# A change to a kernel

A Trainium2 kernel in Tile. Each change is traced through the code before it is run; then its result is given, and at the end why.

## The inputs

From the reference program:

~~~python
D_MODEL = 1024
BATCH = 1
SEQ = 2048
DEPTH = 1
GRID_W = 64
CTX_LEN = 256
D_MIX = D_MODEL
D_S5 = D_MIX // 2
S5_GROUP = 16
S5_GROUPS = D_S5 // S5_GROUP
S5_STATE = 64
D_LRU = D_MIX - D_S5
LRU_HEADS = 8
LRU_HEAD_DIM = D_LRU // LRU_HEADS
CONV_W = 4
CONV_LEFT = CONV_W // 2
LRU_C = 8.0
D_IN = D_S5 + 2 * D_LRU
D_FF = -(-(8 * D_MODEL) // (3 * 256)) * 256
N_DIR = 2
EPS = 1e-6
kernel_name = "hybrid_s5_rglru_dit_block"
_drawn_inputs = setup_inputs
def setup_inputs(seed: int = 0) -> dict:
    key = jax.random.key(seed)
    ks = jax.random.split(key, 32)
    f32 = jnp.float32
    def nrm(k, shape, scale):
        return scale * jax.random.normal(k, shape, f32)
    L, G, N, P = DEPTH, S5_GROUPS, S5_STATE, S5_GROUP
    n_idx = jnp.arange(N, dtype=f32)
    a_pow_c = jax.random.uniform(ks[24], (L, N_DIR, D_LRU), f32, 0.9, 0.999)
    a0 = a_pow_c ** (1.0 / LRU_C)
    return {
        "x": nrm(ks[0], (BATCH, SEQ, D_MODEL), 1.0),
        "c": nrm(ks[1], (BATCH, D_MODEL), 1.0),
        "ctx": nrm(ks[2], (BATCH, CTX_LEN, D_MODEL), 1.0),
        "c_ctx": nrm(ks[3], (D_MODEL,), 1.0),
        "w_ada": nrm(ks[4], (L, D_MODEL, 6 * D_MODEL), D_MODEL ** -0.5),
        "b_ada": nrm(ks[5], (L, 6 * D_MODEL), 0.02),
        "norm_gains": 1.0 + nrm(ks[6], (L, 4, D_MODEL), 0.05),
        "w_in": nrm(ks[7], (L, D_MODEL, D_IN), D_MODEL ** -0.5),
        "s5_a_re": -0.5 + nrm(ks[8], (L, N_DIR, G, N), 0.01),
        "s5_a_im": math.pi * n_idx + nrm(ks[9], (L, N_DIR, G, N), 0.01),
        "s5_log_dt": jax.random.uniform(ks[10], (L, N_DIR, G), f32, math.log(1e-3), math.log(1e-1)),
        "s5_b_re": nrm(ks[11], (L, N_DIR, G, N, P), (2 * P) ** -0.5),
        "s5_b_im": nrm(ks[12], (L, N_DIR, G, N, P), (2 * P) ** -0.5),
        "s5_c_re": nrm(ks[13], (L, N_DIR, G, P, N), (2 * N) ** -0.5),
        "s5_c_im": nrm(ks[14], (L, N_DIR, G, P, N), (2 * N) ** -0.5),
        "s5_d": nrm(ks[15], (L, D_S5), 1.0),
        "s5_w_glu": nrm(ks[16], (L, D_S5, D_S5), D_S5 ** -0.5),
        "s5_b_glu": nrm(ks[17], (L, D_S5), 0.01),
        "lru_conv_w": nrm(ks[18], (L, CONV_W, D_LRU), CONV_W ** -0.5),
        "lru_conv_b": nrm(ks[19], (L, D_LRU), 0.01),
        "lru_w_rg": nrm(ks[20], (L, N_DIR, LRU_HEADS, LRU_HEAD_DIM, LRU_HEAD_DIM), LRU_HEAD_DIM ** -0.5),
        "lru_b_rg": nrm(ks[21], (L, N_DIR, D_LRU), 0.01),
        "lru_w_ig": nrm(ks[22], (L, N_DIR, LRU_HEADS, LRU_HEAD_DIM, LRU_HEAD_DIM), LRU_HEAD_DIM ** -0.5),
        "lru_b_ig": nrm(ks[23], (L, N_DIR, D_LRU), 0.01),
        "lru_lambda": jnp.log(a0) - jnp.log1p(-a0),
        "w_out": nrm(ks[25], (L, D_MIX, D_MODEL), D_MIX ** -0.5),
        "w_ffn_in": nrm(ks[26], (L, D_MODEL, 2 * D_FF), D_MODEL ** -0.5),
        "w_ffn_out": nrm(ks[27], (L, D_FF, D_MODEL), D_FF ** -0.5),
    }
def setup_inputs(seed=0):
    import zlib
    import numpy as np
    out = dict(_drawn_inputs(seed))
    spreads = {}
    factors = {'ctx': 116.838,
     's5_a_re': 64.0,
     's5_a_im': 61.112,
     's5_log_dt': 64.0,
     's5_b_re': 64.0,
     's5_b_im': 64.0,
     's5_c_re': 64.0,
     's5_c_im': 64.0,
     's5_w_glu': 2.784,
     's5_b_glu': 200.0,
     'lru_conv_b': 5.479,
     'lru_b_rg': 64.0,
     'lru_b_ig': 42.917}
    for name, (base, spread) in spreads.items():
        noise = np.random.default_rng([zlib.crc32(name.encode()), seed]).standard_normal(out[name].shape)
        drawn = base * np.exp(spread * noise) if base else spread * noise
        out[name] = jnp.asarray(drawn.astype(out[name].dtype))
    for name, factor in factors.items():
        out[name] = (out[name] * factor).astype(out[name].dtype)
    return out
~~~

## The kernel

This version passes the check below. Parts that the changes do not touch are left out, as marked.

~~~python
import math
from contextlib import ExitStack
from itertools import cycle
import concourse.bass as bass
import concourse.tile as tile
from concourse import mybir
from concourse.masks import make_identity
F32 = mybir.dt.float32
F32R = mybir.dt.float32r
I32 = mybir.dt.int32
AF = mybir.ActivationFunctionType
ALU = mybir.AluOpType
MUL, ADD, SUB = ALU.mult, ALU.add, ALU.subtract
PSUM = bass.MemoryType.PSUM
DRAM = bass.MemoryType.DRAM
D = 1024
KT = 8
# ... lines 18 to 28 left out
NPAIR = 16
# ... lines 30 to 32 left out
C_C, C_BADA, C_G = 0, 16, 64
C_BGLU, C_CW, C_CB, C_BRG, C_BIG, C_LAM = 0, 4, 20, 24, 32, 40
XC = 2 + CTX + 3 + SEQ + 1
XO = XC - 3
LAT = CTX + 3
class Hybrid:
    def __init__(self, ctx, tc, A, out):
        self.ctx, self.tc, self.nc, self.A, self.out = ctx, tc, tc.nc, A, out
    def pool(self, es, name, bufs, side="left", **kw):
        kw["side"] = side
        return es.enter_context(self.tc.tile_pool(name=name, bufs=bufs, reuse_waits="tile", **kw))
# ... lines 44 to 50 left out
    def split(self, hi, lo, src, eng=None):
        self.hi(hi, src)
        self.lo(lo, src, hi, eng)
    def mm3(self, ps, wh, wl, xh, xl, first, last):
        mm = self.nc.tensor.matmul
        mm(ps, wh, xh, start=first, stop=False)
        mm(ps, wh, xl, start=False, stop=False)
        mm(ps, wl, xh, start=False, stop=last)
    def square(self, junk, x, ss):
        self.nc.scalar.activation(junk, x, AF.Square, scale=D ** -0.5, accum_out=ss)
# ... lines 61 to 76 left out
    def cmul(self, ore, oim, are, aim, bre, bim, t0, t1, eng=None):
        e = eng or self.nc.vector
        e.tensor_tensor(t0, are, bre, op=MUL)
        e.tensor_tensor(t1, aim, bim, op=MUL)
        e.tensor_tensor(ore, t0, t1, op=SUB)
        e.tensor_tensor(t0, are, bim, op=MUL)
        e.tensor_tensor(t1, aim, bre, op=MUL)
        e.tensor_tensor(oim, t0, t1, op=ADD)
    def run(self):
        nc, tc, ctx = self.nc, self.tc, self.ctx
        self.cp = cp = self.pool(ctx, "const", 1)
        self.dr = ctx.enter_context(tc.tile_pool(name="dram", bufs=1, space=DRAM))
        self.ident = cp.tile([128, 128], F32, name="ident")
        make_identity(nc, self.ident)
# ... lines 91 to 94 left out
        self.colsA = cp.tile([128, 96], F32, name="colsA")
        self.colsB = cp.tile([128, 48], F32, name="colsB")
        self.A1 = cp.tile([128, KT, 2], F32, name="A1")
        self.B1 = cp.tile([128, KT, 2], F32, name="B1")
        self.A2 = cp.tile([128, KT], F32, name="A2")
        self.B2 = cp.tile([128, KT], F32, name="B2")
        self.g1 = cp.tile([128, D], F32, name="g1")
        self.g2 = cp.tile([128, D], F32, name="g2")
        self.cs = cp.tile([128, KT, 2], F32, name="cs")
        d = self.dr
        self.HD = [d.tile([KT, 128, 512], F32, name=f"HD{n}") for n in range(4)]
        tl = lambda nm, n, sh: [d.tile(sh, F32, name=f"{nm}{i}") for i in range(n)]
        self.UD = tl("UD", 4, [128, T, NCOL])
        self.PKE = tl("PKE", NPAIR // 2, [2, 128, 512])
        self.PKC = tl("PKC", 4, [4, 128, 512])
        self.MD = tl("MD", 4, [4, 128, 256])
        self.TAB = tl("TAB", NPAIR, [128, 2, 2, NPOS])
# ... lines 112 to 114 left out
        self.YS5 = d.tile([128, 4, SEQ], F32, name="YS5")
        self.YLRU = d.tile([128, 4, SEQ], F32, name="YLRU")
        self.OSD = tl("OSD", 16, [128, D])
        self.X1D = tl("X1D", 16, [128, D])
        self.VD = [[d.tile([128, 4, 512], F32, name=f"V{h}{nm}") for nm in self.OPS] for h in range(2)]
        self.AD = {nm: [d.tile([128, SEQ // 2], F32, name=f"{nm}_{f}") for f in range(NFF // 2)] for nm in self.PRODUCTS}
        self.front()
        self.mix()
        self.mix2()
        self.mix3()
# ... lines 125 to 131 stand in the diff
    ENDS = (range(6), range(6, 8))
    def front(self):
        self.ies, self.ues = ExitStack(), ExitStack()
        self.wip = self.pool(self.ies, "winp", 1)
        self.wxp = self.pool(self.ies, "winx", 1)
        self.htp = self.pool(self.ies, "htp", 1)
# ... lines 138 to 152 stand in the diff
            for _ in prep:
                next(self.rest)
    def mix(self):
        def run(gen, fill, each=None):
            owed = 0.0
            for want in gen:
                if each:
                    next(each, None)
                owed += want
                while owed > 0:
                    owed -= next(fill, 1e9)
        aes, bes, self.wes = ExitStack(), ExitStack(), ExitStack()
        lru = self.lru(aes, bes)
        def first():
            yield from self.rest
            self.ies.close()
        with ExitStack() as es:
            ada = self.ada_s5(es)
            fill = first()
            for _ in range(self.AHEAD):
                next(fill)
            with self.tc.manual_schedule(engines={self.nc.tensor.engine}):
                run(self.s5_main(es), fill, ada)
            for g in (ada, fill):
                for _ in g:
                    pass
            next(lru)
        self.mm = (lru, aes, bes)
    def mix2(self):
# ... lines 182 to 185 left out
        with self.tc.manual_schedule(engines={nc.tensor.engine, nc.scalar.engine, nc.vector.engine}):
            for kind, n in lru:
                if not fill:
                    fill = self.lru_fill(self.fes)
                for _ in range(n):
                    next(fill[kind])
            for f in fill.values():
                for _ in f:
                    pass
            self.evict()
    def mix3(self):
        lru, aes, bes = self.mm
        aes.close()
# ... lines 199 to 222 stand in the diff
            (C_CW, 16, A["lru_conv_w"][0].rearrange("i (k p) -> (i k) p", p=128)),
            (C_CB, 4, A["lru_conv_b"][0].rearrange("(k p) -> k p", p=128)),
            (C_BRG, 8, A["lru_b_rg"][0].rearrange("i (k p) -> (i k) p", p=128)),
            (C_BIG, 8, A["lru_b_ig"][0].rearrange("i (k p) -> (i k) p", p=128)),
            (C_LAM, 8, A["lru_lambda"][0].rearrange("i (k p) -> (i k) p", p=128)),
        ):
            nc.sync.dma_start(rb[r0:r0 + n, :], src)
        yield
        pa = ps.tile([128, 512], F32, name="vr0")
        nc.tensor.transpose(pa[:, :96], ra, self.ident[:96, :96])
# ... lines 233 to 265 stand in the diff
            c0 = col0 + m * 128
            if place:
                wh, wl = (t.rearrange("p a (b f) -> p (a b) f", f=128) for t in place[m])
            else:
# ... lines 270 to 275 stand in the diff
    HT = 12
    def ht(self, i):
        return self.htp.tile([128, 2, 512], F32R, name=f"ht{i % self.HT}")
    def wx(self, i):
        return self.wxp.tile([128, 2, 512], F32R, name=f"wx{i}")
    def end_rest(self, n, m, pu, ut):
        nc = self.nc
        if m >= 4:
            nc.scalar.activation(ut, pu, AF.Gelu_apprx_tanh)
            nc.sync.dma_start(self.GGD[m - 4][:, (n - 1) * 512:n * 512], ut)
        elif n == 0:
            nc.scalar.activation(ut[:, :CTX].rearrange("p (j t) -> p t j", t=T),
                                 pu[:, :CTX].rearrange("p (t j) -> p t j", t=T), AF.Copy)
            nc.sync.dma_start(self.XRD[m][:, 0:CTX], ut[:, :CTX])
        else:
            for t in range(2):
                nc.scalar.activation(ut.rearrange("p (c t r) -> p t r c", c=8, t=2)[:, t],
                                     pu.rearrange("p (t r c) -> p t r c", t=2, c=8)[:, t], AF.Copy)
            dst = self.XRD[m][:, CTX:CTX + SEQ].rearrange("p (c x) -> p c x", c=8)
            nc.sync.dma_start(dst[:, :, (n - 1) * 64:n * 64], ut.rearrange("p (c x) -> p c x", c=8))
    def u_pass(self, es):
        nc, A = self.nc, self.A
        sp = self.pool(es, "us", 2)
        whole = lambda i: self.ht(i).bitcast(F32).rearrange("p a f -> p (a f)")
        def load(n):
            if n == 0:
                xt = [whole(8 + i) for i in range(2)]
                src = A["ctx"][0].rearrange("(j t) d -> t j d", t=T)
                for t in range(T):
                    nc.sync.dma_start(xt[t // 4][32 * (t % 4):32 * (t % 4) + 32, :], src[t])
                return [(xt[i], i * 128) for i in range(2)]
            tiles = []
            src = A["x"][0].rearrange("(b p t) d -> b p t d", b=2, t=T)
            for b in range(2):
                for i in range(2):
                    xt = xp.tile([128, D], F32, name="xt")
                    nc.sync.dma_start(xt, src[b, :, 2 * n - 2 + i, :])
                    tiles.append((xt, i * 256 + b * 128))
            return tiles
        def norm(tiles, junk):
            nt = len(tiles)
            ss = sp.tile([128, 4], F32, name="ss")
            rs = sp.tile([128, 4], F32, name="rs")
            for i, (x, _) in enumerate(tiles):
                self.square(junk, x, ss[:, i:i + 1])
            self.rstd(sp, rs[:, :nt], ss[:, :nt], nt, f"u{nt}")
            for i, (x, _) in enumerate(tiles):
                nc.scalar.activation(x, x, AF.Copy, scale=rs[:, i:i + 1])
        def turn(n, tiles, hts, ks):
            cond = 1 if n == 0 else 0
            ntok = 128 * len(tiles)
            for k in ks:
                pt = pst.tile([128, 512], F32, name="pt")
                for x, c0 in tiles:
                    nc.tensor.transpose(pt[:, c0:c0 + 128], x[:, k * 128:(k + 1) * 128], self.ident)
                ht = self.ht(8 * n + k)
                y = xp.tile([128, 512], F32, name="y", bufs=3)
                a, b = self.A1[:, k, cond:cond + 1], self.B1[:, k, cond:cond + 1]
                if k % 2:
                    nc.scalar.activation(y[:, :ntok], pt[:, :ntok], AF.Identity, scale=a, bias=b)
                else:
                    nc.vector.tensor_scalar(y[:, :ntok], pt[:, :ntok], a, b, op0=MUL, op1=ADD)
                self.hi(ht[:, 0, :ntok], y[:, :ntok])
                self.lo(ht[:, 1, :ntok], y[:, :ntok], ht[:, 0, :ntok])
                if n < 4:
                    nc.sync.dma_start(self.HD[n][k][:, :ntok], y[:, :ntok])
                hts.append(ht)
        def product(n, m, hts, after):
            ntok = 512 if n else CTX
            pu = psu.tile([128, 512], F32, name="pu")
            wh, wl = ws[m]
            for k in range(KT):
                self.mm3(pu[:, :ntok], wh[:, k, :], wl[:, k, :], hts[k][:, 0, :ntok], hts[k][:, 1, :ntok],
                         k == 0, k == KT - 1)
                after(m * KT + k)
            ut = sp.tile([128, 512], F32, name="ut")
            if m >= 4:
                self.end_rest(n, m - 4, pu, ut)
            elif n == 0:
                uv = ut[:, :CTX].rearrange("p (t j) -> p t j", t=T)
                nc.scalar.activation(uv[:, ::-1, :], pu[:, :CTX].rearrange("p (t j) -> p t j", t=T), AF.Copy)
                nc.sync.dma_start(self.UD[m][:, :, 0:NC_], uv)
                nc.sync.dma_start(self.UD[m][:, :, NPOS:NCOL], uv)
            else:
                uv = ut.rearrange("p (t j) -> p t j", t=2)
                nc.scalar.activation(uv[:, ::-1, :], pu.rearrange("p (t j) -> p t j", t=2), AF.Copy)
                s0 = T - 2 * n
# ... lines 363 to 385 stand in the diff
            for m in range(6):
                if (n, m) == (4, 2):
                    place = [(self.ht(40 + 2 * i), self.ht(41 + 2 * i)) for i in range(2)]
                    self.wrest = self.load_w_in(768, None, raw, place)
                product(n, m, hts, after)
                yield 5.2
            hts = nh or hts
        self.hts = hts
        self.wrest += self.load_w_in(1024, self.wip, raw)
        xes.close()
        es.close()
# ... lines 397 to 422 left out
    def s5_prep(self, es):
        nc, A, v = self.nc, self.A, self.nc.vector
        p = self.pool(es, "s5p", 1, side="right")
        st = self.pool(es, "s5st", 2, side="right")
        ps = self.pool(es, "s5pps", 2, side="right", space=PSUM)
        psk = self.pool(es, "s5psk", 1, side="right", space=PSUM)
        small = lambda nm: p.tile([128, 32], F32, name=nm)
        yield
        rows = st.tile([128, 512], F32, name="et")[:96, :128]
        ldt = p.tile([96, 2], F32, name="s5ldt")
        nc.gpsimd.dma_start(rows[0:32, :], A["s5_a_re"][0].rearrange("d (k g) n -> (d k) (g n)", g=2))
        nc.gpsimd.dma_start(rows[32:64, :], A["s5_a_im"][0].rearrange("d (k g) n -> (d k) (g n)", g=2))
        nc.gpsimd.dma_start(ldt[64:96, :], A["s5_log_dt"][0].rearrange("d (k g) -> (d k) g", g=2))
        v.tensor_copy(rows[64:96, :].rearrange("r (g n) -> r g n", g=2),
# ... lines 437 to 452 stand in the diff
            for d in range(2):
                nc.sync.dma_start(braw[:, c, d * 16:(d + 1) * 16, :],
                                    A[nm][0, d].rearrange("(k g) n q -> (g n) k q", g=2))
        HP = NPAIR // 4
        w = [p.tile([128, HP * 144], F32, name=f"s5w{i}") for i in range(4)]
        cts = []
        for c, nm in enumerate(("s5_c_re", "s5_c_im")):
            for d in range(2):
                cts.append((c, d, w[2 * c + d][:, :512].rearrange("p (b g n) -> p b g n", b=4, g=2)))
                for g in range(2):
                    nc.sync.dma_start(cts[-1][2][:, :, g, :], A[nm][0, d].rearrange("(b g) q n -> (g q) b n", g=8))
        yield
        dt, _ = self.exp(p, ld, "d", False)
        x, th, k, r = small("s5x"), small("s5th"), small("s5k"), small("s5r")
        v.tensor_tensor(x, are, dt, op=MUL)
# ... lines 468 to 490 left out
        while n < 8:
            bc = lambda c: pw[:, c, n, :].unsqueeze(1).to_broadcast([128, n, 32])
            self.cmul(pw[:, 0, n + 1:2 * n + 1, :], pw[:, 1, n + 1:2 * n + 1, :],
                      pw[:, 0, 1:n + 1, :], pw[:, 1, 1:n + 1, :], bc(0), bc(1), t0[:, :n, :], t1[:, :n, :])
# ... lines 495 to 500 left out
        v.tensor_tensor(a, are, are, op=MUL)
# ... lines 502 to 504 left out
        v.tensor_tensor(a, nr, are, op=MUL)
# ... lines 506 to 508 left out
        v.tensor_tensor(a, abim, are, op=MUL)
# ... lines 510 to 524 left out
        yield
        craw = p.tile([128, 2, 32, 16], F32, name="s5c")
        def turn_c(c, d, ct):
            pp = ps.tile([128, 512], F32, name="pp")
            for b in range(4):
                nc.tensor.transpose(pp[:, b * 128:(b + 1) * 128], ct[:, b].rearrange("p g n -> p (g n)"), self.ident)
            ppv = pp.rearrange("p (k g q) -> p k g q", g=2, q=16)
            for g in range(2):
                h = slice(g * 64, (g + 1) * 64)
                v.tensor_copy(craw[h, c, d * 16:(d + 1) * 16, :], ppv[h, :, g, :])
        for c, d, ct in cts:
            turn_c(c, d, ct)
        tables = self.s5_tables(p, st, fh, fl)
        bb = p.tile([128, 2, 32, 16], F32, name="s5bbar")
# ... lines 539 to 549 stand in the diff
        lag = None
        yield
        for k0 in range(0, NPAIR, HP):
            k4 = k0 // HP
            lhs = lhss[k4 % 2]
# ... lines 555 to 563 stand in the diff
                def cpow(n, b, sign):
                    out = p.tile([128, 2, HP, n, 16], F32, name=f"s5pow{n}")
                    x0 = w[0][:, :HP * n * 16].rearrange("p (k t q) -> p k t q", k=HP, t=n)
                    x1 = w[1][:, :HP * n * 16].rearrange("p (k t q) -> p k t q", k=HP, t=n)
                    y0 = w[2][:, :HP * n * 16].rearrange("p (k t q) -> p k t q", k=HP, t=n)
                    y1 = w[3][:, :HP * n * 16].rearrange("p (k t q) -> p k t q", k=HP, t=n)
                    sh = [128, HP, n, 16]
                    pq = pw[:, :, 0:n, ks]
                    if rev:
                        pq = pq[:, :, ::-1, :]
                    pc = lambda c: pq[:, c].rearrange("p t k -> p k t").unsqueeze(3).to_broadcast(sh)
                    bc = lambda c: b[:, c, ks].unsqueeze(2).to_broadcast(sh)
                    flat = lambda q: q.rearrange("p k t q -> p (k t q)")
                    v.tensor_tensor(x0, pc(0), bc(0), op=MUL)
                    v.tensor_tensor(x1, pc(1), bc(1), op=MUL)
                    nc.gpsimd.tensor_tensor(flat(out[:, 0]), flat(x0), flat(x1), op=SUB)
                    x0, x1 = y0, y1
                    v.tensor_tensor(x0, pc(0), bc(1), op=MUL)
                    v.tensor_tensor(x1, pc(1), bc(0), op=MUL)
# ... lines 583 to 588 left out
                next(tables)
                if lag:
                    lag()
                yield
                for k in range(0, HP, 2):
                    pp = ps.tile([128, 512], F32, name="pp")
                    for i in range(2):
                        for c in range(2):
                            nc.tensor.transpose(pp[:, (i * 2 + c) * 128:(i * 2 + c) * 128 + 128],
                                                bap[:, c, k + i].rearrange("p t q -> p (t q)"), self.ident)
                    et = st.tile([128, 512], F32, name="et")
                    nc.scalar.activation(et, pp, AF.Copy)
                    nc.sync.dma_start(
                        self.PKE[(k0 + k) // 2][:, :, d * 256:(d + 1) * 256].rearrange("k p x -> p k x"),
                        et.rearrange("p (k x) -> p k x", k=2))
                cap = cpow(9, craw, -1)
                next(tables)
                i0 = 0 if rev else 1
                for c in range(2):
                    o = d * 256 + c * 128
                    nc.sync.dma_start(self.PKC[k4][:, :, o:o + 128].rearrange("k p x -> p k x"),
# ... lines 610 to 634 stand in the diff
        nc, v = self.nc, self.nc.vector
        jr = p.tile([128, NPOS], F32, name="jramp")
        nc.gpsimd.iota(jr, pattern=[[1, NPOS]], base=0, channel_multiplier=0, allow_small_or_imprecise_dtypes=True)
        hpi = p.tile([128, 1], F32, name="halfpi")
        nc.gpsimd.memset(hpi, 0.5 * math.pi)
        for k in range(NPAIR):
            f = st.tile([128, 2, NPOS], F32, name="tbf")
            w = st.tile([128, 2, NPOS], F32, name="tbw")
            for d in range(2):
                nc.scalar.activation(f[:, d], jr, AF.Copy, scale=fh[:, d * 16 + k:d * 16 + k + 1])
# ... lines 645 to 648 left out
            tb = st.tile([128, 2, 2, NPOS], F32, name="tb")
# ... lines 650 to 656 left out
            yield
    def s5_main(self, es):
        nc, v = self.nc, self.nc.vector
        p = self.pool(es, "s5m", 2, side="right")
        z = self.pool(es, "s5z", 1, side="right")
        psv = self.pool(es, "s5psv", 2, side="right", space=PSUM)
        self.psy = psy = self.pool(es, "s5psy", 1, side="right", space=PSUM)
        mm = nc.tensor.matmul
        def load(k):
            r0 = (k % 4) * 32
            u = p.tile([128, 2, NCOL], F32, name="u", bufs=3)
            src = self.UD[k // 4][r0:r0 + 32].rearrange("(g q) s j -> s q g j", g=2)
            for s in range(T):
                nc.sync.dma_start(u[s * 16:(s + 1) * 16, :, :], src[s])
            pe = p.tile([128, 2, 2, 128], F32, name="pe")
            nc.sync.dma_start(pe, self.PKE[k // 2][k % 2])
            pc = p.tile([128, 512], F32, name="pc", bufs=3)
            nc.sync.dma_start(pc, self.PKC[k // 4][k % 4])
            md = p.tile([128, 256], F32, name="md", bufs=3)
            nc.sync.dma_start(md, self.MD[k // 4][k % 4])
            tb = p.tile([128, 2, 2, NPOS], F32, name="tab")
            nc.sync.dma_start(tb, self.TAB[k])
            return pe, tb, u, pc, md
        def states(k, d, data):
# ... lines 681 to 688 left out
            cb = tb[:, d, 0, :].unsqueeze(1).to_broadcast([128, 2, NPOS])
            sb = tb[:, d, 1, :].unsqueeze(1).to_broadcast([128, 2, NPOS])
# ... lines 691 to 696 left out
            rho = self.rho[:, d * 16 + k:d * 16 + k + 1].to_broadcast([128, NPOS])
# ... lines 698 to 700 left out
            cb = tb[:, d, 0, NC_ - 1:NPOS - 1].unsqueeze(1).to_broadcast([128, 2, NJ])
            sb = tb[:, d, 1, NC_ - 1:NPOS - 1].unsqueeze(1).to_broadcast([128, 2, NJ])
# ... lines 703 to 728 left out
        data, prev = load(0), None
        for k in range(NPAIR):
            sts = [states(k, 0, data)]
            nxt = load(k + 1) if k + 1 < NPAIR else None
            yield self.S5_FILL
            sts.append(states(k, 1, data))
# ... lines 735 to 737 left out
            data = nxt
            yield self.S5_FILL
        yield 2 * self.S5_FILL
        outputs(*prev)
    def rest_pass(self, es):
        nc = self.nc
        st = self.pool(es, "ist", 2)
        ps = self.pool(es, "ips", 2, space=PSUM)
        MORE = 4
        places = cycle([lambda i=i: self.wx(i) for i in range(MORE)] + [lambda i=i: self.ht(i) for i in range(32, 40)])
        def fetch(n, k):
            ntok = 512 if n else CTX
            ht = next(places)()
            y = st.tile([128, 512], F32, name="hty", bufs=4)
            nc.sync.dma_start(y[:, :ntok], self.HD[n][k][:, :ntok])
            self.split(ht[:, 0, :ntok], ht[:, 1, :ntok], y[:, :ntok])
            return ht
        hts = self.hts
        for n, after in ((4, 0), (0, 1), (1, 2), (2, 3), (3, None)):
            ntok = 512 if n else CTX
            nxt = []
            def more(upto):
                if after is not None:
                    nxt.extend(fetch(after, k) for k in range(len(nxt), upto))
            for i in range(6 if n else 2):
                more(min(MORE, i + 1 if n else 2 * i + 2))
                pu = ps.tile([128, 512], F32, name="pu")
                wh, wl = self.wrest[i]
                for k in range(KT):
                    self.mm3(pu[:, :ntok], wh[:, k, :], wl[:, k, :], hts[k][:, 0, :ntok], hts[k][:, 1, :ntok],
                             k == 0, k == KT - 1)
                self.end_rest(n, i + 2, pu, st.tile([128, 512], F32, name="iev"))
                yield 5.4 if n else 2.8
            more(KT)
            hts = nxt
    def lru(self, es, bes):
        nc, A, v = self.nc, self.A, self.nc.vector
        p = self.pool(es, "lru", 1)
        p2 = self.pool(es, "lru2", 2)
        ps = self.pool(es, "lrups", 2, space=PSUM)
        cB = self.colsB
# ... lines 779 to 784 left out
        w, _ = self.exp(p, z, "l", False, (128, 8))
# ... lines 786 to 799 left out
        def load(m):
            xs = p.tile([128, XC], F32, name="xs")
            nc.gpsimd.memset(xs[:, 0:2], 0.0)
            nc.gpsimd.memset(xs[:, 2 + CTX:2 + LAT], 0.0)
            nc.gpsimd.memset(xs[:, XC - 1:XC], 0.0)
            nc.sync.dma_start(xs[:, 2:2 + CTX], self.XRD[m][:, 0:CTX])
            nc.sync.dma_start(xs[:, 2 + LAT:XC - 1], self.XRD[m][:, CTX:CTX + SEQ])
            wr = p.tile([128, 4, 128], F32, name="lwr")
            nc.gpsimd.memset(wr, 0.0)
            for i, nm in enumerate(("lru_w_rg", "lru_w_ig")):
                for h in range(2):
                    hs = slice(h * 64, (h + 1) * 64)
                    nc.sync.dma_start(wr[hs, i::2, hs], A[nm][0, :, 2 * m + h].rearrange("d a b -> a d b"))
            return xs, wr
# ... lines 814 to 821 left out
        def parts(wr, xc):
            wh, wl = (p.tile([128, 4, 128], F32R, name=nm, bufs=2) for nm in ("lwh", "lwl"))
# ... lines 824 to 840 left out
        H = (XO + 1) // 2
# ... lines 842 to 855 left out
        xs, wr = load(0)
# ... lines 857 to 859 left out
        pb = self.pool(bes, "lrub", 2, side="right")
        psb = self.pool(bes, "lrupsb", 2, side="right", space=PSUM)
        yield "g", 4
        xs, wr = load(1)
# ... lines 864 to 866 left out
        for m in range(4):
# ... lines 868 to 898 left out
            if m < 2:
                xs, wr = load(m + 2)
            nxt = []
# ... lines 902 to 919 left out
    def split_w_out(self, pool, raws):
        ws = []
        for k, raw in enumerate(raws):
            wh, wl = pool.tile([128, D], F32R, name=f"woh{k}"), pool.tile([128, D], F32R, name=f"wol{k}")
# ... lines 924 to 928 left out
        mm(ps, xh, wh, start=first, stop=False)
        mm(ps, xh, wl, start=False, stop=False)
        mm(ps, xl, wh, start=False, stop=last)
    def lru_fill(self, es):
        nc, A, v = self.nc, self.A, self.nc.vector
        p = self.pool(es, "gw", 1, side="right")
        st = self.pool(es, "gst", 2, side="right")
        ps = self.pool(es, "gps", 4, side="right", space=PSUM)
# ... lines 937 to 973 left out
        def out():
            ys = [load_o(i) for i in range(2)]
            for i in range(16):
# ... lines 977 to 979 left out
                for h in range(2):
                    cs = slice(h * 512, (h + 1) * 512)
# ... lines 982 to 991 left out
    def ada_sum(self, i, acc, tile):
        nc, A = self.nc, self.A
# ... lines 994 to 1003 left out
    def ada_row(self, g, i, gi, rows, bank):
# ... lines 1005 to 1008 left out
        for h in range(2):
            cs = slice(h * 512, (h + 1) * 512)
# ... lines 1011 to 1027 left out
    def ada_s5(self, es):
        wp = self.pool(es, "alw", 2, side="right")
# ... lines 1030 to 1032 left out
        for i in (3, 4):
            acc = wp.tile([128, D], F32, name="alacc", bufs=1)
# ... lines 1035 to 1041 left out
    def ffn(self):
        nc, A, v = self.nc, self.A, self.nc.vector
        xsrc = A["x"][0].rearrange("(b p t) d -> b p t d", b=2, t=T)
        with ExitStack() as es:
# ... lines 1046 to 1049 left out
            xp = self.pool(xes, "fxn", 1, side="right")
# ... lines 1051 to 1056 left out
            def tile_out(it):
# ... lines 1058 to 1066 left out
                for h in range(2):
                    cs = slice(h * 512, (h + 1) * 512)
# ... lines 1069 to 1073 left out
            junk = xp.tile([128, D], mybir.dt.bfloat16, name="fjunk")
# ... lines 1075 to 1082 left out
            def norm(xt):
                ss, rs = pt.tile([128, 1], F32, name="fss"), pt.tile([128, 1], F32, name="frs")
                self.square(junk, xt, ss)
                self.rstd(pt, rs, ss, 1, "f")
                xn = xp.tile([128, D], F32, name="xn", bufs=6)
                nc.scalar.activation(xn, xt, AF.Copy, scale=rs)
                return xn
# ... lines 1090 to 1095 left out
            def turn(n, xns, ks):
                V = dict(zip(self.OPS, self.VD[n // 2]))
                for k in ks:
                    fy = lambda nm, p=xp: p.tile([128, 512], F32, name=nm, bufs=2)
                    if n == 0:
                        b11, b21 = (turned(xns, q, first[:, q]) for q in (k, k + 4))
                        self.split(self.pre[0][:, k, 0], self.pre[0][:, k, 1], b11)
                        nc.sync.dma_start(V["B21"][:, k], b21)
                    elif n == 1:
                        b11, b21 = first[:, k], first[:, k + 4]
                        b12, b22, t2 = turned(xns, k, fy("fy0")), turned(xns, k + 4, fy("fy1")), fy("fy2", ow)
                        nc.sync.dma_start(V["B22"][:, k], b22)
                        v.tensor_tensor(b11, b12, b11, op=SUB)
                        v.tensor_tensor(t2, b22, b11, op=SUB)
                        self.split(self.pre[1][:, k, 0], self.pre[1][:, k, 1], b11)
                        nc.gpsimd.tensor_tensor(b12, b22, b12, op=SUB)
                        nc.sync.dma_start(V["T3"][:, k], b12)
                        self.split(self.pre[2][:, k, 0], self.pre[2][:, k, 1], t2)
                        v.tensor_tensor(b21, t2, b21, op=SUB)
                        nc.sync.dma_start(V["T4"][:, k], b21)
                    else:
                        for i, nm in enumerate(("T3", "B22") if n % 2 else ("B11", "B21")):
                            nc.sync.dma_start(V[nm][:, k], turned(xns, k + 4 * i, fy(f"fy{i}")))
# ... lines 1119 to 1166 left out
    def load_w_in2(self, ff):
        raw = []
# ... lines 1169 to 1174 left out
    def ffn_in(self, tail):
        nc, A, v = self.nc, self.A, self.nc.vector
        with ExitStack() as es:
            wp = self.pool(es, "fw", 9)
            st = self.pool(es, "fst", 3)
            ep = self.pool(es, "fe", 1)
            ps = self.pool(es, "fps", 6, space=PSUM)
            def weights(raw):
# ... lines 1183 to 1190 left out
                ws = []
# ... lines 1192 to 1200 left out
            stage = lambda: ep.tile([128, D], F32, name="faf", bufs=2)
            g2 = self.ada_sum(5, self.g2, stage)
            order = [f + h * (NFF // 2) for f in range(NFF // 2) for h in range(2)]
            for half in range(2):
                ops = [None] * 7 if half else self.pre + [None] * (7 - self.NPRE)
                for step in range(NFF):
# ... lines 1207 to 1212 left out
                    ws = weights(self.raw)
# ... lines 1214 to 1268 left out
    def ffn_out(self):
        nc, A, v = self.nc, self.A, self.nc.vector
        osrc = self.out[0].rearrange("(b p t) d -> b p t d", b=2, t=T)
        NK, LAST, H = NFF // 2, self.LAST, D // 2
        with ExitStack() as es:
            st = self.pool(es, "gos", 3, side="right")
            wp = self.pool(es, "gow", LAST + self.GAHEAD, side="right")
# ... lines 1276 to 1278 left out
            ps = self.pool(es, "gops", 1, space=PSUM)
# ... lines 1280 to 1282 left out
            def block(nm, k):
                raw = st.tile([128, H], F32, name="graw", bufs=4)
# ... lines 1285 to 1304 left out
            def load(an, bn, k, ts):
                raw = matrix(bn, k, ts[0] > 0)
                w = wp.tile([128, 2, H], F32R, name="gw")
                self.split(w[:, 0], w[:, 1], raw)
                cs = slice(ts[0] * 128, (ts[-1] + 1) * 128)
                y = st.tile([128, D], F32, name="gys")
                nc.sync.dma_start(y[:, cs], self.AD[an][k][:, cs])
                a = ap.tile([128, 2, D], F32R, name="ga")
                self.split(a[:, 0, cs], a[:, 1, cs], y[:, cs])
                return w, a
            def product(po, w, a, t, first, last):
                ts = slice(t * 128, (t + 1) * 128)
                self.mm3r(po, a[:, 0, ts], a[:, 1, ts], w[:, 0], w[:, 1], first, last)
# ... lines 1318 to 1335 left out
            junk = yp.tile([128, D], mybir.dt.bfloat16, name="gjunk")
            def final(it, y, x1):
                t, late = it % 8, it >= 8
# ... lines 1339 to 1400 left out
~~~

## The check

Each version is built for the chip and then run in the instruction-level simulator with its race detector on. The run must end, and the outputs must be finite and agree with the reference within bounds. A version can fail by a data race, a semaphore race, a deadlock, NaN or inf, wrong values, a read of memory that it has not written, or a refusal by the build. The simulator fills memory that was never written with NaN and refuses most reads of bytes that still belong to an earlier tile. Tile gives a tile its slot at its first write; tiles of one tag take their slots in the order in which the code first writes them, while other ready work may be reordered; a deadlock over slots is found when the kernel is built.

## Change 1, to the kernel above

~~~diff
--- before.py
+++ after.py
@@ -125,7 +125,6 @@
         self.ffn()
     AHEAD = 2
     S5_FILL = 3.9
-    VW = 5
     XB = 5
     NPRE = 3
     LAST, GAHEAD = 3, 3
@@ -138,15 +137,21 @@
         with ExitStack() as pes, ExitStack() as ves:
             prep = self.s5_prep(pes)
             next(prep)
-            vec = self.vectors(ves, prep)
-            next(vec)
-            next(prep)
-            self.u = self.u_pass(self.ues)
-            next(self.u)
-            for _ in vec:
-                pass
-            next(self.u)
-            ves.close()
+            nc = self.nc
+            with self.tc.manual_schedule(engines={nc.tensor.engine, nc.scalar.engine, nc.vector.engine}):
+                vec = self.vectors(ves)
+                next(vec)
+                next(prep)
+                self.u = self.u_pass(self.ues)
+                next(self.u)
+                next(vec)
+                for _ in range(3):
+                    next(prep)
+                for _ in vec:
+                    pass
+                next(self.u)
+                ves.close()
+                next(self.u)
             for _ in self.u:
                 next(prep, None)
             self.rest = self.rest_pass(self.ies)
@@ -199,24 +204,24 @@
         self.wo = self.split_w_out(self.pool(self.wes, "wo_b", 1), self.woraw)
         self.fes.close()
         bes.close()
-    def vectors(self, es, prep):
+    def vectors(self, es):
         nc, A = self.nc, self.A
         p = self.pool(es, "vec", 1, side="right")
-        wp = self.pool(es, "vecw", self.VW, side="right")
+        wp = self.pool(es, "vecw", 5, side="right")
         ps = self.pool(es, "vecps", 1, space=PSUM)
         ra = p.tile([96, 128], F32, name="ra")
         nc.sync.dma_start(ra[0:8, :], A["c"].rearrange("b (k p) -> (b k) p", p=128))
         nc.sync.dma_start(ra[8:16, :], A["c_ctx"].rearrange("(k p) -> k p", p=128))
         nc.sync.dma_start(ra[16:64, :], A["b_ada"][0].rearrange("(k p) -> k p", p=128))
         nc.sync.dma_start(ra[64:96, :], A["norm_gains"][0].rearrange("i (k p) -> (i k) p", p=128))
-        ada = []
-        def load():
-            k, h = divmod(len(ada), 2)
-            w = wp.tile([128, D], F32, name="wada")
+        lent = [self.ht(i) for i in (7, 10, 0, 1, 2, 3, 11)] + [self.wx(i) for i in range(4)]
+        ada = [q.bitcast(F32).rearrange("p a f -> p (a f)") for q in lent]
+        ada += [wp.tile([128, D], F32, name="wada") for _ in range(16 - len(ada))]
+        for i, w in enumerate(ada):
+            k, h = divmod(i, 2)
             nc.sync.dma_start(w, A["w_ada"][0, k * 128:(k + 1) * 128, h * D:(h + 1) * D])
-            ada.append(w)
-        for _ in range(self.VW):
-            load()
+        cz = p.tile([128, KT, 32], F32, name="cz")
+        nc.gpsimd.memset(cz, 0.0)
         rb = p.tile([48, 128], F32, name="rb")
         for r0, n, src in (
             (C_BGLU, 4, A["s5_b_glu"][0].rearrange("(k p) -> k p", p=128)),
@@ -233,33 +238,30 @@
         nc.vector.tensor_copy(self.colsA, pa[:, :96])
         nc.scalar.activation(self.cs.rearrange("p k c -> p c k"),
                              self.colsA[:, 0:16].rearrange("p (c k) -> p c k", c=2), AF.Silu)
+        nc.scalar.activation(cz[:, :, 0:2], self.cs, AF.Copy)
         pb = ps.tile([128, 512], F32, name="vrb")
-        vr = [ps.tile([128, 512], F32, name=f"vr{i}") for i in range(4)]
+        vr = ps.tile([128, 512], F32, name="vr")
+        yield
         for k in range(KT):
-            if k == 3:
-                nc.tensor.transpose(pb[:, :48], rb, self.ident[:48, :48])
-                nc.vector.tensor_copy(self.colsB, pb[:, :48])
-                next(prep)
-            for h in range(2):
-                for i in range(2):
-                    nc.tensor.matmul(vr[2 * h + i][:2, :], self.cs[:, k, :], ada[2 * k + h][:, i * 512:(i + 1) * 512],
-                                     start=k == 0, stop=k == KT - 1)
-                if len(ada) < 16:
-                    load()
-        next(prep)
-        rows = [wp.tile([128, D], F32, name="wada") for _ in range(2)]
-        for i in range(4):
-            nc.vector.tensor_copy(rows[i // 2][:2, (i % 2) * 512:(i % 2 + 1) * 512], vr[i][:2, :])
-        acc = ps.tile([128, 512], F32, name="vr0")[:, :32].rearrange("p (m c) -> p m c", c=2)
-        for m in range(16):
-            nc.tensor.transpose(acc[:, m, :], rows[m // 8][:2, (m % 8) * 128:(m % 8 + 1) * 128], self.ident[:2, :2])
+            for q in range(4):
+                nc.tensor.matmul(vr[q * 32:q * 32 + 32, :], cz[:, k, :],
+                                 ada[2 * k + q // 2][:, q % 2 * 512:q % 2 * 512 + 512], start=k == 0, stop=k == KT - 1)
+        nc.tensor.transpose(pb[:, :48], rb, self.ident[:48, :48])
+        nc.vector.tensor_copy(self.colsB, pb[:, :48])
+        rows = p.tile([128, 512], F32, name="vrow")
+        nc.vector.tensor_copy(rows, vr)
+        acc = ps.tile([128, 512], F32, name="vr0")
+        for j in range(4):
+            nc.tensor.transpose(acc[:, j * 128:(j + 1) * 128], rows[:, j * 128:(j + 1) * 128], self.ident)
+        av = acc.rearrange("p (j h i x) -> p h i j x", j=4, h=2, i=2)[:, :, :, :, 0:2]
         b1 = p.tile([128, 8], F32, name="b1")
         nc.vector.tensor_scalar(b1, self.colsA[:, C_BADA + 8:C_BADA + 16], 1.0, None, op0=ADD)
-        bc = lambda ap: ap.unsqueeze(2).to_broadcast([128, 8, 2])
-        nc.vector.tensor_tensor(self.B1, acc[:, 0:8, :], bc(self.colsA[:, C_BADA:C_BADA + 8]), op=ADD)
-        nc.vector.tensor_tensor(self.A1, acc[:, 8:16, :], bc(b1), op=ADD)
-        nc.vector.tensor_tensor(self.A1, self.A1, bc(self.colsA[:, C_G:C_G + 8]), op=MUL)
-    def load_w_in(self, col0, pool, stage, place=None):
+        bc = lambda ap: ap.rearrange("p (i j) -> p i j", i=2).unsqueeze(3).to_broadcast([128, 2, 4, 2])
+        b1v, a1v = (q.rearrange("p (i j) c -> p i j c", i=2) for q in (self.B1, self.A1))
+        nc.vector.tensor_tensor(b1v, av[:, 0], bc(self.colsA[:, C_BADA:C_BADA + 8]), op=ADD)
+        nc.vector.tensor_tensor(a1v, av[:, 1], bc(b1), op=ADD)
+        nc.vector.tensor_tensor(a1v, a1v, bc(self.colsA[:, C_G:C_G + 8]), op=MUL)
+    def load_w_in(self, col0, pool, stage, place=None, late=False):
         ws = []
         src = self.A["w_in"][0].rearrange("(k p) f -> p k f", p=128)
         for m in range(len(place or range(4))):
@@ -270,6 +272,9 @@
                 wh, wl = (pool.tile([128, KT, 128], F32R, name=f"win{nm}{m}") for nm in "hl")
             raw = stage()
             self.nc.sync.dma_start(raw, src[:, :, c0:c0 + 128])
+            if late:
+                ws.append((wh, wl, raw))
+                continue
             self.split(wh, wl, raw)
             ws.append((wh, wl))
         return ws
@@ -363,23 +368,35 @@
                 nc.sync.dma_start(self.UD[m][:, s0:s0 + 2, NC_:NPOS], uv)
         stages = (whole(i).rearrange("p (k f) -> p k f", k=KT) for i in (4, 5, 6, 7, 10, 11))
         xs = load(0)
+        ws = self.load_w_in(0, self.wip, lambda: next(stages), late=True)
+        yield
         norm(xs, whole(10))
-        yield
-        ws = self.load_w_in(0, self.wip, lambda: next(stages))
         yield
         psu = self.pool(es, "upsu", 2, space=PSUM)
         xes = ExitStack()
         xp = self.pool(xes, "ux", self.XB)
         pst = self.pool(xes, "upst", 3, space=PSUM)
         hts = []
-        turn(0, xs, hts, range(KT))
-        ws += self.load_w_in(512, None, lambda: next(stages), [(self.wx(2 * i), self.wx(2 * i + 1)) for i in range(2)])
+        ws += self.load_w_in(512, None, lambda: next(stages), [(self.wx(2 * i), self.wx(2 * i + 1)) for i in range(2)], True)
+        turn(0, xs, hts, range(4))
+        for i in range(6):
+            self.split(*ws[i])
+            ws[i] = ws[i][:2]
+            turn(0, xs, hts, range(4 + i, min(KT, 5 + i)))
+        nxt = load(1)
+        for m in range(6):
+            product(0, m, hts, lambda i: None)
+        yield
+        junk = lambda: xp.tile([128, D], mybir.dt.bfloat16, name="junk", bufs=1)
+        norm(nxt, junk())
+        hts = []
+        turn(1, nxt, hts, range(KT))
         raw = lambda: xp.tile([128, D], F32, name="xt").rearrange("p (k f) -> p k f", k=KT)
-        for n in range(5):
+        for n in range(1, 5):
             nxt, nh = None, []
             if n < 4:
                 nxt = load(n + 1)
-                norm(nxt, xp.tile([128, D], mybir.dt.bfloat16, name="junk", bufs=1))
+                norm(nxt, junk())
             def after(i):
                 if nxt and i in (22, 26, 30, 34, 40, 41, 42, 43):
                     turn(n + 1, nxt, nh, (len(nh),))
@@ -437,16 +454,19 @@
                       ldt[64:96, :].unsqueeze(2).to_broadcast([32, 2, 64]))
         prm = p.tile([128, 96], F32, name="s5prm")
         are, aim, ld = prm[:, 0:32], prm[:, 32:64], prm[:, 64:96]
-        drow = p.tile([16, 32], F32, name="s5drow")
-        nc.gpsimd.dma_start(drow, A["s5_d"][0].rearrange("(k r) -> k r", r=32))
+        drow = p.tile([4, 128], F32, name="s5drow")
+        nc.gpsimd.dma_start(drow, A["s5_d"][0].rearrange("(k r) -> k r", r=128))
         yield
         pp = ps.tile([128, 512], F32, name="pp")
         nc.tensor.transpose(pp[:, :96], rows, self.ident[:96, :96])
         v.tensor_copy(prm, pp[:, :96])
         pp = ps.tile([128, 512], F32, name="pp")
-        nc.tensor.transpose(pp[:32, :16], drow, self.ident[:16, :16])
-        dcol = p.tile([32, 16], F32, name="s5dcol")
-        v.tensor_copy(dcol, pp[:32, :16])
+        dturn = p.tile([4, 128], F32, name="s5dturn")
+        v.tensor_copy(dturn.rearrange("a (k q g) -> a k g q", k=4, g=2),
+                      drow.rearrange("a (k g q) -> a k g q", k=4, g=2))
+        nc.tensor.transpose(pp[:, :4], dturn, self.ident[:4, :4])
+        dcol = p.tile([128, 4], F32, name="s5dcol")
+        v.tensor_copy(dcol, pp[:, :4])
         yield
         braw = p.tile([128, 2, 32, 16], F32, name="s5b")
         for c, nm in enumerate(("s5_b_re", "s5_b_im")):
@@ -539,11 +559,14 @@
         u0, u1 = (w[i][:, :512].rearrange("p (k q) -> p k q", q=16) for i in range(2))
         bc = lambda q: q.unsqueeze(2).to_broadcast([128, 32, 16])
         self.cmul(bb[:, 0], bb[:, 1], braw[:, 0], braw[:, 1], bc(fr), bc(fi), u0, u1)
-        mask = p.tile([32, 16], F32, name="s5mask")
-        v.tensor_tensor(mask, self.ident[:32, 0:16], self.ident[:32, 16:32], op=ADD)
-        dm = p.tile([32, NPAIR, 16], F32, name="s5dm")
-        v.tensor_tensor(dm, mask.unsqueeze(1).to_broadcast([32, NPAIR, 16]),
-                        dcol.unsqueeze(2).to_broadcast([32, NPAIR, 16]), op=MUL)
+        mask, m32 = p.tile([128, 16], F32, name="s5mask"), p.tile([128, 32], F32, name="s5m32")
+        v.tensor_tensor(m32, self.ident[:, 0:32], self.ident[:, 32:64], op=ADD)
+        for i in (2, 3):
+            v.tensor_tensor(m32, m32, self.ident[:, i * 32:i * 32 + 32], op=ADD)
+        v.tensor_tensor(mask, m32[:, 0::2], m32[:, 1::2], op=ADD)
+        dm = p.tile([128, 4, 16], F32, name="s5dm")
+        v.tensor_tensor(dm, mask.unsqueeze(1).to_broadcast([128, 4, 16]),
+                        dcol.unsqueeze(2).to_broadcast([128, 4, 16]), op=MUL)
         lhss = [p.tile([128, HP, 2, 2, 32], F32, name=f"s5lhs{i}") for i in range(2)]
         for q in lhss:
             nc.gpsimd.memset(q, 0.0)
@@ -555,9 +578,9 @@
             for d in range(2):
                 for g in range(2):
                     h = slice(g * 64, (g + 1) * 64)
-                    v.tensor_copy(lhs[h, :, d, :, g * 16:(g + 1) * 16],
+                    v.tensor_copy(lhs[h, :, d, :, g::2],
                                   bb[h, :, d * 16 + k0:d * 16 + k0 + HP, :].rearrange("p c k q -> p k c q"))
-            kx = st.tile([32, HP, 15, 16], F32, name="s5kx", bufs=1)
+            kx = st.tile([128, 15, 16], F32, name="s5kx")
             for d in (1, 0):
                 ks = slice(d * 16 + k0, d * 16 + k0 + HP)
                 rev = d == 1
@@ -610,25 +633,24 @@
                                       cap[:, c, :, i0:i0 + 8, :].rearrange("p k t q -> p k (t q)"))
                 def lag(k4=k4, d=d, cap=cap, kx=kx, lhs=lhs):
                     i1 = d
-                    pk = psk.tile([32, HP, 128], F32, name="pk")
-                    for k in range(HP):
-                        for c in range(2):
-                            nc.tensor.matmul(pk[:, k], lhs[:, k, d, c, :],
+                    pk = psk.tile([128, 128], F32, name="pk")
+                    for c in range(2):
+                        for k in range(HP):
+                            nc.tensor.matmul(pk[k * 32:k * 32 + 32, :], lhs[:, k, d, c, :],
                                              cap[:, c, k, i1:i1 + 8, :].rearrange("p t q -> p (t q)"),
                                              start=c == 0, stop=c == 1)
-                    pkv = pk.rearrange("p k (t q) -> p k t q", q=16)
-                    mid = kx[:, :, 7, :]
+                    pkv = pk.rearrange("p (t q) -> p t q", q=16)
+                    mid = kx[:, 7, :]
                     if d == 1:
-                        v.tensor_copy(kx[:, :, 0:8, :], pkv)
-                        v.tensor_tensor(mid, mid, dm[:, k4 * HP:(k4 + 1) * HP, :], op=ADD)
+                        v.tensor_copy(kx[:, 0:8, :], pkv)
+                        v.tensor_tensor(mid, mid, dm[:, k4, :], op=ADD)
                         return
-                    v.tensor_copy(kx[:, :, 8:15, :], pkv[:, :, 1:8, :])
-                    v.tensor_tensor(mid, mid, pkv[:, :, 0, :], op=ADD)
+                    v.tensor_copy(kx[:, 8:15, :], pkv[:, 1:8, :])
+                    v.tensor_tensor(mid, mid, pkv[:, 0, :], op=ADD)
                     for s in range(T):
-                        for g in range(2):
-                            self.nc.sync.dma_start(
-                                self.MD[k4][:, s * 16:(s + 1) * 16, g * 128:(g + 1) * 128].rearrange("k q c -> q k c"),
-                                kx[g * 16:(g + 1) * 16, :, s:s + 8, :].rearrange("q k t p -> q k (t p)"))
+                        self.nc.sync.dma_start(
+                            self.MD[k4][:, s * 16:(s + 1) * 16, :].rearrange("k q (g c) -> k (q g) c", g=2),
+                            kx[:, s:s + 8, :].rearrange("p t q -> p (t q)"))
                 yield
         lag()
     def s5_tables(self, p, st, fh, fl):
~~~

### Trace

1. Inventory.
   - `front`: tensor, scalar and vector issue in code order across the first turns; `vectors` loses its `prep` argument.
   - `vectors`: eleven `ht`/`wx` tiles lent for `w_ada`, five `wada`, new `cz`, `vr` as one bank, `vrow`, `acc`, views `av`, `b1v`, `a1v`.
   - `load_w_in`: `late` returns `(wh, wl, raw)` unsplit.
   - `u_pass`: block 0 leaves the loop; splits interleave with `turn(0)`; `turn(1)` follows.
   - `s5_prep`: `drow`, `dturn`, `dcol`, `mask`, `m32`, `dm` on 128 partitions; `lhs` columns interleaved; `kx` [128,15,16]; `pk` [128,128] by quadrant; MD stores halved in number.

2. Generator turns. The first `next(vec)` ends at the yield after the `rb` loads; the second emits the `pa` transpose, `colsA`, `cs` and `cz`. `prep` is advanced once before the u loads and three times after. The last `for _ in vec` emits the matmuls and A1/B1. `next(self.u)` then gives `norm(xs, whole(10))`; the next, after `ves.close()`, reaches the end of `product(0, 5)`. A1/B1 are traced before `turn(0)` reads them. Might moved prep work need colsB, now written later? The printed prep lines read `prm`, `drow` and their own tiles, never colsB; lines 468 to 524 are partly left out and nothing is assumed of them.

3. Number of turns. Block 0 used to yield six times, and now yields once after all its products. The remaining u loop gives 4 × 6 = 24 product yields. Printed prep yields are five up to `craw`, one before the k0 loop, and 4 × 2 × 2 = 16 in it, 22 in all. Were any left over, `for _ in prep: next(self.rest)` finishes them. `next(tables)` still runs 4 × 2 × 2 = 16 times for 16 yields. No count breaks.

4. Lent slots. `lent` is ht7, 10, 0, 1, 2, 3, 11 and wx0..3: 11 tiles of 4096 bytes, and 5 `wada` make 16 with `bufs` 5. `load(0)` takes ht8 and ht9. The four late raws take ht4, 5, 6, 7. Is the new ht7 overwriting ada[0] before its matmuls? Its DMA is traced before the k = 0 matmuls that read the old ht7. A slot goes to the new tile only after the old one is released, and the release depends on all accessors of the old tile, those matmuls included. So the DMA waits on PE.

5. Can that wait close a cycle? The k = 0 matmuls need cz and the w_ada loads, none of which waits for that slot to be handed on to the new ht7. PE work ahead of them is the `pa` transpose and prep's transposes, fed by `ra` and the gpsimd loads. The new ht7 is read only by `self.split(*ws[3])`, later in scalar/vector order. Sync is outside the manual set, so other ready DMAs may go ahead. There is no cycle.

6. The other reuses. The norm junk is ht10, traced after the matmuls on old ht10. The second `load_w_in` takes ht10 and ht11 as stages and wx0..3 as places, also after them. `turn(0)` writes ht0..3; then i = 0 splits ht4 and turns k = 4 into ht4; i = 3 splits ht7 and turns k = 7; i = 4 and 5 give `range(8, 8)` and `range(9, 8)`→`range(9, 8)` clipped, both empty. Correction of the notation: `range(4 + i, min(8, 5 + i))` is (8, 8) and (9, 8), both empty. Eight tiles in `hts`, as needed.

7. Block 1. `turn(1)` writes ht8..11 and ht0..3, traced after all block 0 products. xs in ht8/9 was last read by k = 7. Block 2 inside block 1 takes ht4..7 at i = 22..34, then ht8 at i = 40, just after m = 5, k = 0 read hts[0]. The `xt` tag holds four tiles of five, and `load(2)` follows `turn(1)`, so the four are released. Block 1 is normed before being turned, and `n < 4` still stores HD[1].

8. PSUM. `vecps` has tags vr0, vrb, vr: 3 banks. With s5pps 2 and s5psk 1 that is 6. After the close, upsu 2 and upst 3 give 8. `pa` and `acc` share vr0; `pa` is copied out first.

9. The ada matmuls. Output q is vr[32q:32q+32] × 512 fp32, one bank, column tile 0/32/64/96; lhsT is cz[:, k, :], 32 columns. Does start for q = 1 clear q = 0? The Trainium skill's PSUM page gives the zero region as the bank × the quadrants written, so quadrants are separate groups, and the output start partition legally chooses the column tile. `cz` is memset fully and then columns 0:2 overwritten, so all 128 rows of `vr` are defined before `copy(rows, vr)`.

10. Indices of `av`. Row 32q + c with q = 2h + i holds columns 1024h + 512i + .... Transpose j puts it at acc[x, 128j + 64h + 32i + c], exactly `(j h i x)` with x = 32. Feature k = 4i + j matches `"p (i j) c"`. Middle case h = 1, i = 0, j = 2: w_ada columns 1280..1407, k = 2 of the scale, with b_ada column 10. Last: h = 1, i = 1, j = 3 gives k = 7. Three free dims, one PSUM input: legal.

11. D term. drow[a, 32k + 16g + q] goes to dturn[a, 32k + 2q + g]; dcol holds it per partition. m32[p, j] = 1 iff p mod 32 = j; mask sums 2q and 2q + 1, so mask[p, q'] = 1 iff q = q'. dm[:, k4] pairs column a = k4 with pairs 4k4..4k4 + 3. Correct.

12. `lag`. `g::2` puts 16 values at columns 2q + g; the zero halves persist in both lhs buffers. pk[32k..] takes c = 0 start, c = 1 stop. With c outermost four groups are open in one bank, but in four quadrants, which step 9's rule keeps apart. d = 1 fills kx 0..7, d = 0 fills 8..14 and adds into 7: all 15 rows written before the stores. Each closure binds its own kx; `bufs` 2 at 960 bytes is less than one of 3840.

13. MD store. The destination is [4, 32, 128], row step 128 after merging (q g); the source is [128, 128]. Does the differing shape refuse? The unchanged `nc.sync.dma_start(pe, self.PKE[k // 2][k % 2])` moves [128,512] into [128,2,2,128], so equal shape is not demanded there, though that case keeps dim 0. Flat order p = 32k + 2q + g meets k, (q g): row 16s + q, columns 128g + (t q'), what `s5_main` loads. s = 0 covers rows 0..15, s = 7 rows 112..127. The source steps partitions in dim 0 only.

14. Space. The vec pools add cz 1024 and vrow 2048 bytes; the later ux pool, 5 × 4096 plus y and junk, is larger than that phase. kx shrinks by 1920 bytes, more than dturn, drow and m32 add. No tight total arises.

15. Weighing. No wrong index, unwritten byte or cycle was found. The riskiest access is the DMA into new ht7 traced ahead of the old tile's readers, closed by the release depending on every accessor. The split partition dim of the MD store is the remaining doubt. The forecast is a pass.

Verdict before the run: it passes the check (chance of passing: 77 in 100).

### Result

The version passed the check. It also gave the right result on a Trainium2 chip.

## Why change 1 passed

A near version deadlocked:

~~~text
DeadlockException: Deadlock detected!
Tile xt_984 (needed by I-985, InstDMACopy from kernel.py::317) is waiting for a slot of tag 'xt' (without tag= or offset=, a tile's tag is its name) of pool 'ux' (bufs=5); all of that tag's slots are held by xt_695, xt_697, xt_699, xt_701, xt_982.
Tile ht7_683 (needed by I-686, InstActivation from kernel.py::48) is waiting for a slot of tag 'ht7' (without tag= or offset=, a tile's tag is its name) of pool 'htp' (bufs=1); all of that tag's slots are held by ht7_366.
[cut]
~~~

From that version to this one:

~~~diff
--- before.py
+++ after.py
@@ -379,9 +379,9 @@
         hts = []
         ws += self.load_w_in(512, None, lambda: next(stages), [(self.wx(2 * i), self.wx(2 * i + 1)) for i in range(2)], True)
-        turn(0, xs, hts, range(2))
+        turn(0, xs, hts, range(4))
         for i in range(6):
             self.split(*ws[i])
             ws[i] = ws[i][:2]
-            turn(0, xs, hts, range(2 + 2 * i, min(KT, 4 + 2 * i)))
+            turn(0, xs, hts, range(4 + i, min(KT, 5 + i)))
         nxt = load(1)
         for m in range(6):
~~~

The tight place is in `u_pass`, where the late w_in stages and block 0's `ht` tiles share one-slot tags. `stages` begins at 4, 5, 6, 7, so the raw tile of `ws[i]` for i = 0 to 3 sits in `ht4` to `ht7` until `self.split(*ws[i])` reads it. `turn(0, ...)` writes k into `ht(k)`. With `turn(0, xs, hts, range(4))` and then `range(4 + i, min(KT, 5 + i))`, k = 4 to 7 each come right after the split of the stage they replace; k = 7 comes at i = 3.

The near version starts with `range(2)` and uses `range(2 + 2 * i, min(KT, 4 + 2 * i))`. Its k = 4 and 5 come at i = 1 and k = 6 and 7 at i = 2, so `ht7` is rewritten before `self.split(*ws[3])`. The message has I-686, an InstActivation, needing ht7_683 while ht7_366 holds the slot. ht7_366 is likely that raw stage. `manual_schedule` keeps scalar and vector in code order, so the later split cannot go first. xt_984 likely waits only as a consequence: four of the holders are likely block 1's tiles, whose turn likely cannot finish while the activation is stuck.

The rule comes from the code (one buffer, code order on those engines) and the message. Deadlock is found at build, so no near-version program exists for the chip.

The trace in hindsight. The deciding facts are in step 6: "i = 0 splits ht4 and turns k = 4 into ht4; i = 3 splits ht7 and turns k = 7", with i = 4 and 5 empty. The recount agrees. It treats them as indices and never says that turning k = 7 before the split would be a cycle. Steps 5 and 15 put the risk on the DMA into the new `ht7` instead, not on the activation that replaces it.

Step 1 is false in putting `drow` and `dturn` on 128 partitions: both are `[4, 128]`, while `dcol`, `mask`, `m32` and `dm` are on 128.

Step 2 is false in "`prep` is advanced once before the u loads": `front` has two `next(prep)` before `next(self.u)`, then three.

Step 3 rests partly on left-out lines for its prep yields. The pass settles step 13's doubt about the MD store shape.

To carry over. When splits of staged weights are interleaved with writes that reuse the stages' one-buffer tags under a manual engine order, list for each rewritten tag the trip that last reads the old tile and the trip that writes the new one; where both are on one engine that the manual order keeps in code order, the read must come first in code.
